# A change to a kernel

A Trainium2 kernel in Tile for eight cores. Each change is traced through the code before it is run; then its result is given, and at the end why.

## The inputs

From the reference program:

~~~python
D_MODEL = 1024
BATCH = 1
SEQ = 256
DEPTH = 2
GRID_W = 64
HEAD_DIM = 64
A_Q_HEADS = 8
A_KV_HEADS = 2
ROPE_THETA = 10000.0
Q_BLOCK = 128
B_HEADS = 4
WIN_R = 8
WIN_C = 16
C_HEADS = 4
CONV_K = 5
GDN_CHUNK = 64
N_EXPERTS = 32
N_GROUPS = 8
TOP_K = 2
D_EXPERT = 512
DN_ALPHA = (2 * DEPTH) ** 0.25
DN_BETA = (8 * DEPTH) ** -0.25
A_Q_W = A_Q_HEADS * HEAD_DIM
A_KV_W = A_KV_HEADS * HEAD_DIM
B_W = B_HEADS * HEAD_DIM
C_W = C_HEADS * HEAD_DIM
IN_SPLITS = (A_Q_W, A_KV_W, A_KV_W,
             B_W, B_W, B_W,
             C_W, C_W, C_W, C_W,
             C_HEADS, C_HEADS, C_HEADS, C_HEADS,
             3 * D_MODEL)
IN_VALUE_BLOCKS = (2, 5, 8)
D_IN = sum(IN_SPLITS)
kernel_name = "hybrid_gqa_natten_gdn_moe_deepnorm"
F32 = jnp.float32
~~~

The reference program's inputs, by name, type and shape, before any split over the cores:

~~~text
x: bfloat16 [1, 256, 1024]
ln0_g: bfloat16 [1024]
ln0_b: bfloat16 [1024]
w_in: bfloat16 [2, 1024, 5648]
q_norm_g: bfloat16 [2, 64]
k_norm_g: bfloat16 [2, 64]
na_rpb: bfloat16 [2, 4, 15, 31]
conv_w: bfloat16 [2, 5, 768]
A_log: bfloat16 [2, 2, 4]
dt_bias: bfloat16 [2, 2, 4]
gdn_norm_g: bfloat16 [2, 64]
w_branch_a: bfloat16 [2, 512, 1024]
w_branch_b: bfloat16 [2, 256, 1024]
w_branch_c: bfloat16 [2, 256, 1024]
w_out: bfloat16 [2, 1024, 1024]
ln1_g: bfloat16 [2, 1024]
ln1_b: bfloat16 [2, 1024]
w_router: bfloat16 [1024, 32]
router_bias: bfloat16 [32]
w1: bfloat16 [2, 32, 1024, 512]
w3: bfloat16 [2, 32, 1024, 512]
w2: bfloat16 [2, 32, 512, 1024]
ln2_g: bfloat16 [2, 1024]
ln2_b: bfloat16 [2, 1024]
~~~

## The kernel

This version passes the check below. Parts that the changes do not touch are left out, as marked.

~~~python
from contextlib import ExitStack
import numpy as np
import concourse.bass as bass
from concourse import mybir
F32 = mybir.dt.float32
F32R = mybir.dt.float32r
BF = mybir.dt.bfloat16
ACT = mybir.ActivationFunctionType
ALU = mybir.AluOpType
AX = mybir.AxisListType
MUL, ADD, SUB, MAX, MIN, EQ, GE, GT = (
    ALU.mult, ALU.add, ALU.subtract, ALU.max, ALU.min, ALU.is_equal, ALU.is_ge, ALU.is_gt,
)
ALPHA = 4.0 ** 0.25
NEG = -1.0e30
CAP = 64
GROUPS = [list(range(8))]
DUMP = None
NOSYNC = mybir.DependencyInfo(mybir.DependencyClass.NoSync, mybir.DependencyReason.DATA)
SYNC = mybir.DependencyInfo(mybir.DependencyClass.Sync, mybir.DependencyReason.DATA)
def input_shard_spec():
    all8 = ("core_a", "core_b", "hbm")
    return {
        "x": (None, all8, None),
        "na_rpb": (None, ("core_a", "core_b"), None, None),
        "A_log": (None, "hbm", ("core_a", "core_b")),
        "dt_bias": (None, "hbm", ("core_a", "core_b")),
        "w1": (None, all8, None, None),
        "w3": (None, all8, None, None),
        "w2": (None, all8, None, None),
    }
def _pack(c):
    offs, cols, o = {}, [], 0
    for k, v in c.items():
        v = np.asarray(v, np.float32)
        offs[k] = (o, v.shape[-1])
        o += v.shape[-1]
        cols.append(v)
    return offs, np.ascontiguousarray(np.concatenate(cols, -1))
# ... lines 40 to 110 left out
def kernel(tc, ins, outs):
    nc = tc.nc
    V, S, G, PE = nc.vector, nc.scalar, nc.gpsimd, nc.tensor
    dbg = {}
    with ExitStack() as st:
        cp = st.enter_context(tc.tile_pool(name="cp", bufs=1))
        wp = st.enter_context(tc.tile_pool(name="wp", bufs=1))
        ep = st.enter_context(tc.tile_pool(name="ep", bufs=8))
        wk = st.enter_context(tc.tile_pool(name="wk", bufs=1))
# ... lines 120 to 122 left out
        PB = {"mix": {"g": 3, "a": 2, "b": 1, "m": 2}, "moe": {"w": 4, "o": 2, "m": 2}}
        def PS(tag="m", dt=F32, kind=[None]):
            cnt[0] += 1
            return ppool[0].tile([128, 512 if dt != BF else 1024], dt, tag=tag, bufs=PB[phase[0]][tag], name=f"ps{tag}{cnt[0]}")
        phase = ["mix"]
        def T(shape, tag, dt=F32, pool=None):
            cnt[0] += 1
            return (pool or cur[0]).tile(shape, dt, tag=tag, name=f"{tag}_{cnt[0]}")
        def dump(n, ap):
            if DUMP is not None and (DUMP is True or n in DUMP):
                if ap.dtype == F32R:
                    ap = ap.bitcast(F32)
                d = nc.dram_tensor("dbg_" + n, list(ap.shape), ap.dtype)
                nc.sync.dma_start(out=d[:], in_=ap)
                dbg[n] = "dbg_" + n
        def mm(out, lhsT, rhs, start, stop, **kw):
            return PE.matmul(out, lhsT=lhsT, rhs=rhs, start=start, stop=stop, **kw)
        def f32(ap):
            return ap.bitcast(F32) if ap.dtype == F32R else ap
        gate = [None]
        def order(late, early):
            tc.add_manual_dep(late.ins, early.ins.name, NOSYNC, reason="order on one engine")
        def ldma(out, in_, eng=None):
            i = (eng or nc.sync).dma_start(out=out, in_=in_)
            if gate[0] is not None:
                tc.add_manual_dep(i.ins, gate[0].ins.name, SYNC, reason="load behind exchange")
            return i
# ... lines 150 to 156 left out
        def load_in(l):
            W = {}
# ... lines 159 to 198 left out
        def load_rpb(l, W):
            hk = T([64, 5, 64], "hk", BF, wp)
            rap = ins["na_rpb"][l, 0, bass.ds(podd * 2 + 4, 5), :]
            ldma(hk[:], bass.AP(rap.tensor, rap.offset - 48, [[1, 64], [31, 5], [1, 64]]))
            W["hk"] = hk
        def load_br(l):
            wbr = T([128, 8, 1024], "wbr", BF, wp)
            ldma(wbr[:, 0:4, :], ins["w_branch_a"][l].rearrange("(h p) n -> p h n", p=128))
            ldma(wbr[:, 4:6, :], ins["w_branch_b"][l].rearrange("(h p) n -> p h n", p=128))
            ldma(wbr[:, 6:8, :], ins["w_branch_c"][l].rearrange("(h p) n -> p h n", p=128))
            wo = T([128, 8, 1024], "wo", BF, wp)
            ldma(wo[:], ins["w_out"][l].rearrange("(k p) n -> p k n", p=128))
            return wbr, wo
        def load_ew(l, i):
            e, j = i // 3, i % 3
            if j < 2:
                a = T([128, 8, 512], "ew", BF, ep)
            else:
                a = T([128, 4, 1024], "ew", BF, ep)
            ldma(a[:], ins[("w1", "w3", "w2")[j]][l, e].rearrange("(k p) n -> p k n", p=128))
            return a
# ... lines 220 to 240 left out
        K = {}
# ... lines 242 to 254 left out
        lnp = {}
        def sigm3(src, dst, shape, tag, sl=slice(0, 128), lns=None, act=False, after=None):
            c = T([128] + shape[1:], tag)
            if act:
# ... lines 259 to 297 left out
        def hi_add(hs):
            def f(t, b):
                bb = b.unsqueeze(2).to_broadcast([128, 8, 32])
                V.tensor_tensor(hs[:, :, 0:32], t, bb, op=ADD)
                V.tensor_tensor(t, t, bb, op=ADD)
            return f
        def split(src, hs, eng=None):
            (V.tensor_copy if eng is None else eng)(hs[:, :, 0:32], src)
            return V.tensor_tensor(hs[:, :, 32:64], src, hs[:, :, 0:32], op=SUB)
        def exchange(pairs, src=None, **kw):
            if src is not None:
                pairs = [(pairs, src)]
            dsts = [d for d, _ in pairs]
            with tc.collective(replica_groups=GROUPS, shared_outs=dsts, sems=1) as cc:
                (recv,) = cc.sems
                inc = 0
                for d, s in pairs:
                    inc += cc.remote_dma_broadcast_einops(d, s, remote_sem=recv, **kw)
                cc.wait_inc(recv, inc, acquire=dsts)
        def open_ag():
            hag = T([128, 2, 8, 256], "hag", BF, wk)
            ces = ExitStack()
            cc = ces.enter_context(tc.collective(replica_groups=GROUPS, shared_outs=[hag[:]], sems=2))
            return hag, cc, ces
        def warm(src, n, tag="m"):
            ps = PS(tag)
            for _ in range(n):
                mm(ps[0:64, 0:src.shape[1]], src[:, 0:64], src, True, True)
# ... lines 326 to 374 left out
        def attend(scores, nt, va, tg, pt, rq=None):
            m = T([128, 2], "atm" + tg)
            V.tensor_reduce(m[:, 0:nt], scores, axis=AX.X, op=MAX, negate=True)
            P = T([128, nt, 256], "y2" + tg, F32R)
# ... lines 379 to 404 left out
            PT = T([128, nt * 256], "sA" + tg, F32R)
# ... lines 406 to 410 left out
        H = slice(64, 128)
        L = slice(0, 64)
# ... lines 413 to 415 left out
        for l in range(2):
            scope = ExitStack()
            phase[0] = "mix"
            cur[0] = scope.enter_context(tc.tile_pool(name=f"mix{l}", bufs=1, reuse_waits="tile"))
            ppool[0] = scope.enter_context(tc.tile_pool(name=f"pmix{l}", bufs=1, space=bass.MemoryType.PSUM, reuse_waits="tile"))
            W = Wn
            if l == 0:
                AG = open_ag()
# ... lines 424 to 444 left out
                def load_small():
                    for i, n in enumerate(("ln1_g", "ln1_b", "ln2_g", "ln2_b")):
                        ldma(vr1[16 * i:16 + 16 * i, :], ins[n].rearrange("l (k p) -> (l k) p", p=128))
                    ldma(wr[:], ins["w_router"].rearrange("(k p) n -> p k n", p=128))
                    ldma(rb[:], ins["router_bias"][:].partition_broadcast(128))
# ... lines 450 to 463 left out
            def zproj():
                pz = PS("m")
                for j in range(2):
                    for k in range(8):
                        mm(pz[:, j * 64:(j + 1) * 64], W["wz"][:, k, j * 128:(j + 1) * 128], hs[:, k, :], k == 0, k == 7)
                zv = T([128, 2, 32], "zv")
                V.tensor_reduce(zv[:], pz[:, 0:128].rearrange("p (h a t) -> p h t a", h=2, a=2), axis=AX.X, op=ADD)
                zs = T([128, 2, 32], "zs")
                sigm3(zv[:], zs[:], [128, 2, 32], "zc")
                V.tensor_tensor(zs[:], zs[:], zv[:], op=MUL)
                return zs
            if l:
                zs = zproj()
            def proj(out, w, c0, c1, after=None, nh=2):
                i = 0
                for hl in range(nh):
                    for k in range(8):
                        ins_ = mm(out, w[:, k, c0:c1], hag[:, hl, k, :], i == 0, i == 8 * nh - 1)
                        if after is not None and i == 4:
                            order(ins_, after)
                        i += 1
                return ins_
            pcv = PS("g")
            mark = proj(pcv[0:66, 0:256], W["wc"], 128, 194)
            pcq = PS("g")
            proj(pcq[:, 0:256], W["wc"], 0, 128)
            gate[0] = mark
            wbr, wo = load_br(l)
            EX = [load_ew(l, i) for i in range(4)]
            gate[0] = None
            xq = T([128, 2, 260], "xq", BF)
            xv = T([64, 260], "xv")
            G.memset(xq[:, :, 0:2], 0.0)
            G.memset(xq[:, :, 258:260], 0.0)
            G.memset(xv[:, 0:2], 0.0)
            G.memset(xv[:, 258:260], 0.0)
            with tc.high_priority():
                xg = T([128, 256], "xg")
                V.tensor_copy(xg[64:66, :], pcv[64:66, 0:256])
                S.copy(xv[:, 2:258], pcv[0:64, 0:256])
                pX = PS("a")
                for t in range(2):
                    mm(pX[:, 2 * t:2 * t + 2], xg[64:66, t * 128:(t + 1) * 128], K["ident"][64:66, 64:66], True, True)
                X2 = T([128, 2, 2], "X2")
                V.tensor_copy(X2[:], pX[:, 0:4].rearrange("p (t a) -> p t a", t=2))
                S.copy(xq[:, 0, 2:258], pcq[:, 0:256])
                V.tensor_tensor(xq[:, 1, 2:258], pcq[:, 0:256], xq[:, 0, 2:258], op=SUB)
            Yr = T([128, 8, 64], "Yr")
            YrC = T([128, 8, 32], "YrC")
            gr = T([128, 768], "wc", F32, wp)
            ces = ExitStack()
            cc = ces.enter_context(tc.collective(replica_groups=GROUPS, shared_outs=[Yr[:], YrC[:], gr[:]], sems=4))
            pqk = PS("m")
            for half in range(2):
                proj(pqk[:, half * 256:(half + 1) * 256], W["wq"], half * 128, (half + 1) * 128)
            Xa = T([128, 512], "Xa", F32)
            xac = S.copy(Xa[:], pqk[:])
            va = T([128, 2, 2, 128], "va", F32R)
            for tt in range(2):
                ps = PS("m")
                i = 0
                for hl in range(2):
                    for k in range(8):
                        mm(ps[:, 0:128], hag[:, hl, k, tt * 128:(tt + 1) * 128], W["wt"][:, k, :], i == 0, i == 15)
                        i += 1
                S.copy(va[:, :, tt, :].rearrange("p a (d c) -> p a d c", d=2),
                       ps[:, 0:128].rearrange("p (a c) -> p a c", a=2).unsqueeze(2).to_broadcast([128, 2, 2, 64]))
            hp = ExitStack()
            hp.enter_context(tc.high_priority())
            pyq = PS("g")
            for j in range(10):
                mm(pyq[:, 0:256], W["dq"][:, j % 5, :], xq[:, j // 5, j % 5:j % 5 + 256], j == 0, j == 9)
            sg1 = T([128, 256], "sg1")
            sigm3(pyq[:, 0:256], sg1[:], [128, 256], "sgc1")
            yq = T([128, 256], "yq")
            V.tensor_tensor(yq[:], pyq[:, 0:256], sg1[:], op=MUL)
            sq_ = T([128, 256], "sqq", F32R)
            S.activation(sq_[:], yq[:], ACT.Square)
            pn = PS("g")
            mm(pn[:, 0:256], blkr[:], sq_[:], True, True)
            S.activation(sg1[:], pn[:, 0:256], ACT.Ln, bias=K["e6"])
            S.activation(sg1[:], sg1[:], ACT.Exp, scale=-0.5, bias=K["lnq"])
            qkn = T([128, 256], "qkn", F32)
            V.tensor_tensor(qkn[:], yq[:], sg1[:], op=MUL)
            yc = T([64, 256], "yc")
            V.tensor_scalar(yc[:], xv[:, 0:256], W["cwq"][0:64, 1, 0:1], None, op0=MUL)
            for j in range(1, 5):
                V.scalar_tensor_tensor(yc[:], xv[:, j:j + 256], W["cwq"][0:64, 1, j:j + 1], yc[:], op0=MUL, op1=ADD)
            sg2 = T([64, 256], "sg2")
            sigm3(yc[:], sg2[:], [64, 256], "sgc2", slice(0, 64))
            yv = T([64, 256], "yv", F32)
            V.tensor_tensor(yv[:], yc[:], sg2[:], op=MUL)
            dump(f"qkn{l}", qkn[:]); dump(f"yv{l}", yv[:])
            V.tensor_scalar(X2[:, :, 1], X2[:, :, 1], W["dtb"][:], None, op0=ADD)
            la = T([128, 2, 2], "la")
            V.scalar_tensor_tensor(la[:], X2[:], -1.0, X2[:], op0=MUL, op1=MAX)
            S.activation(la[:], la[:], ACT.Exp, scale=-1.0)
            S.activation(la[:], la[:], ACT.Ln, bias=1.0)
            gl = T([128, 2, 2], "gl")
            V.scalar_tensor_tensor(gl[:, :, 0], X2[:, :, 1], 0.0, la[:, :, 1], op0=MAX, op1=ADD)
            V.tensor_scalar(gl[:, :, 0], gl[:, :, 0], W["nA"][:], None, op0=MUL)
            V.scalar_tensor_tensor(gl[:, :, 1], X2[:, :, 0], 0.0, la[:, :, 0], op0=MIN, op1=SUB)
            glh = T([128, 2, 2, 2], "glh", BF)
            V.tensor_copy(glh[:, 0], gl[:])
            V.tensor_tensor(glh[:, 1], gl[:], glh[:, 0], op=SUB)
            prow = PS("a")
            for t in range(2):
                o = t * 256
                for i in range(2):
                    mm(prow[:, o:o + 256], glh[:, i, t, 0:1].to_broadcast([128, 128]), ub2[:].rearrange("p a b -> p (a b)"), i == 0, False, skip_group_check=True)
                for i in range(2):
                    mm(prow[:, o:o + 128], glh[:, i, t, 1:2].to_broadcast([128, 128]), identb, False, i == 1, skip_group_check=True)
            rowv = prow[:].rearrange("p (t a c) -> p t a c", t=2, a=2)
            pc = PS("a")
            for i in range(2):
                mm(pc[:, 0:2], ub2[:, 0, :], glh[:, i, :, 0], i == 0, i == 1)
            for i in range(2):
                mm(pc[:, 2:4], blkb[:], glh[:, i, :, 0], i == 0, i == 1)
            for i in range(4):
                t = i % 2
                mm(pc[:, 4:8], glh[:, i // 2, t, 0:1].to_broadcast([128, 128]), smb[:, 4 * t:4 * t + 4], i == 0, i == 3)
            cc_ = T([128, 8], "cc")
            V.tensor_copy(cc_[:], pc[:, 0:8])
            gc, glast = cc_[:, 0:2], cc_[:, 2:4]
            cols = T([128, 5, 2], "cols")
            V.tensor_scalar(cols[:, 0, :], gc, -1.0, None, op0=MUL)
            V.tensor_tensor(cols[:, 1, :], gc, gl[:, :, 1], op=ADD)
            V.tensor_tensor(cols[:, 2, :], glast, gc, op=SUB)
            V.tensor_copy(cols[:, 3, :], gc)
            V.tensor_copy(cols[:, 4, :], gl[:, :, 1])
            ecol = T([128, 4, 2], "ecol")
            S.activation(ecol[:], cols[:, 1:5, :], ACT.Exp)
            beg, ekp, eg, bcol = ecol[:, 0, :], ecol[:, 1, :], ecol[:, 2, :], ecol[:, 3, :]
            egl = T([128, 4], "egl")
            S.activation(egl[:], cc_[:, 4:8], ACT.Exp)
            D = T([128, 2, 3, 128], "D")
            V.tensor_tensor(D[:, :, 0:2, :].rearrange("p t a c -> p t (a c)"), rowv.rearrange("p t a c -> p t (a c)"),
                            K["m2"].unsqueeze(1).to_broadcast([128, 2, 256]), op=ADD)
            V.scalar_tensor_tensor(D[:, :, 2, :], rowv[:, :, 1, :], -1.0, K["ms_lo"].unsqueeze(1).to_broadcast([128, 2, 128]), op0=MUL, op1=ADD)
            for t in range(2):
                S.activation(D[:, t, 0:2, :], D[:, t, 0:2, :], ACT.Exp, bias=cols[:, 0, t:t + 1])
                dex = S.activation(D[:, t, 2, :], D[:, t, 2, :], ACT.Exp, bias=cols[:, 1, t:t + 1])
            tc.add_manual_dep(xac.ins, dex.ins.name, NOSYNC, reason="keep the copy off the gate path")
            ek4 = T([128, 2, 4], "ek4")
            V.tensor_tensor(ek4[:], ekp.unsqueeze(2).to_broadcast([128, 2, 4]), K["smask"].rearrange("p (t s) -> p t s", t=2), op=MUL)
            dE = T([128, 2, 128], "dE", F32)
            for t in range(2):
                G.tensor_scalar(dE[:, t, :], K["ident"], eg[:, t:t + 1], None, op0=MUL)
            kn0 = T([64, 256], "kn0", F32)
            S.copy(kn0[:], qkn[H, :])
            pkk = PS("g")
            for t in range(2):
                cs = slice(t * 128, (t + 1) * 128)
                mm(pkk[:, cs], qkn[H, cs], qkn[H, cs], True, True)
            pt_ = PS("g")
            for t in range(2):
                mm(pt_[:, t * 128:(t + 1) * 128], qkn[:, t * 128:(t + 1) * 128], K["ident"], True, True)
            ptv = PS("g")
            for t in range(2):
                mm(ptv[:, t * 64:(t + 1) * 64], yv[:, t * 128:(t + 1) * 128], K["ident"][0:64, 0:64], True, True)
            kkv = pkk[:, 0:256].rearrange("p (t c) -> p t c", t=2)
            NM = T([128, 2, 2, 128], "NM2", F32)
            V.tensor_tensor(NM[:, :, 0, :], kkv, D[:, :, 0, :], op=MUL)
            V.tensor_tensor(NM[:, :, 1, :], kkv, D[:, :, 2, :], op=MUL)
            r = T([128, 2, 128], "rr", F32)
            kp = T([128, 2, 3, 64], "kp", F32)
            qn = T([128, 2, 128], "qn", F32)
            G.memset(qn[:, :, 64:128], 0.0)
            for t in range(2):
                qs, ks = pt_[:, t * 128:t * 128 + 64], pt_[:, t * 128 + 64:t * 128 + 128]
                S.activation(r[:, t, 0:64], ks, ACT.Copy, scale=beg[:, t:t + 1])
                S.activation(r[:, t, 64:128], ptv[:, t * 64:(t + 1) * 64], ACT.Copy, scale=bcol[:, t:t + 1])
            pqk2 = PS("g")
            for t in range(2):
                cs = slice(t * 128, (t + 1) * 128)
                mm(pqk2[:, cs], kn0[:, cs], qkn[L, cs], True, True)
            QKm = T([128, 2, 128], "QKm", F32)
            def late():
                for t in range(2):
                    qs, ks = pt_[:, t * 128:t * 128 + 64], pt_[:, t * 128 + 64:t * 128 + 128]
                    S.activation(qn[:, t, 0:64], qs, ACT.Copy, scale=-1.0)
                    V.tensor_tensor(kp[:, t], ks.unsqueeze(1).to_broadcast([128, 3, 64]),
                                    ek4[:, t, 0:3].unsqueeze(2).to_broadcast([128, 3, 64]), op=MUL)
                V.tensor_tensor(QKm[:], pqk2[:, 0:256].rearrange("p (t c) -> p t c", t=2), D[:, :, 1, :], op=MUL)
            rf = f32(r[:])
            for lev in range(6):
                NMp = NM
                if lev < 5:
                    pq = PS("g")
                    for t in range(2):
                        mm(pq[:, t * 256:t * 256 + 128], NMp[:, t, 1, :], NMp[:, t, 0, :], True, True)
                    if lev < 4:
                        for t in range(2):
                            mm(pq[:, t * 256 + 128:t * 256 + 256], NMp[:, t, 0, :], NMp[:, t, 1, :], True, True)
                    NM = T([128, 2, 2, 128], f"NM{(lev + 1) % 2}", F32R)
                    pqv = pq[:].rearrange("p (t a c) -> p t a c", t=2, a=2)
                    V.tensor_copy(NM[:, :, 0, :], pqv[:, :, 0, :])
                    if lev < 4:
                        S.copy(NM[:, :, 1, :], pqv[:, :, 1, :])
                pa = PS("g")
                for t in range(2):
                    mm(pa[:, t * 128:(t + 1) * 128], f32(NMp[:, t, 0, :]), r[:, t, :], True, True)
                V.tensor_tensor(r[:], rf, pa[:, 0:256].rearrange("p (t c) -> p t c", t=2), op=SUB if lev == 0 else ADD)
                if lev == 0:
                    late()
            dump(f"r{l}", r[:])
            po = PS("g")
            for t in range(2):
                mm(po[:, t * 128:(t + 1) * 128], qn[:, t, :], dE[:, t, :], t == 0, False, skip_group_check=True)
            pS0 = PS("b")
            for t in range(2):
                b0 = mm(pS0[0:64, 0:64], f32(kp[:, t, 0, :]), f32(r[:, t, 64:128]), t == 0, t == 1)
            pA = PS("g")
            for t in range(2):
                mm(pA[:, 64:192], r[:, t, :], kp[:, t, 1:3].rearrange("p s c -> p (s c)"), t == 0, t == 1)
            pS = PS("g")
            for s_ in (1, 2):
                for t in range(2):
                    mm(pS[0:64, s_ * 64:(s_ + 1) * 64], f32(kp[:, t, s_, :]), f32(r[:, t, 64:128]), s_ == 1 and t == 0, False, skip_group_check=True)
            St = T([64, 3, 3, 64], "St")
            AT = T([64, 2, 64], "AT")
            V.tensor_copy(St[:, 0, 0, :], pS0[0:64, 0:64])
            for s_ in (1, 2):
                V.scalar_tensor_tensor(AT[:, s_ - 1, :], K["ident"][0:64, 0:64], egl[0:64, s_:s_ + 1], pA[0:64, s_ * 64:(s_ + 1) * 64], op0=MUL, op1=SUB)
            for s_ in (1, 2):
                psl = pS[0:64, s_ * 64:(s_ + 1) * 64]
                mm(psl, AT[:, s_ - 1, :], St[:, s_ - 1, 0, :], False, True, skip_group_check=True)
                if s_ == 1:
                    V.tensor_copy(St[:, 1, 0, :], psl)
            nfg = K["nfg"][0:64, :].unsqueeze(2).to_broadcast([64, 2, 64])
            V.tensor_tensor(St[:, 2, 1:3, :], psl.unsqueeze(1).to_broadcast([64, 2, 64]), nfg, op=MUL)
            for s_ in range(2):
                G.tensor_tensor(St[:, s_, 1:3, :], St[:, s_, 0:1, :].to_broadcast([64, 2, 64]), nfg, op=MUL)
            for t in range(2):
                mm(po[:, t * 128:(t + 1) * 128], r[:, t, :], QKm[:, t, :], False, False, skip_group_check=True)
            QE = T([64, 256], "QE")
            S.copy(QE[:], po[0:64, 0:256])
            n_ = 0
            for c, s_, j in ((1, 0, 1), (2, 0, 2), (2, 1, 1), (1, 1, 2), (0, 2, 2), (3, 2, 1)):
                n_ += 1
                mm(po[H, c * 64:(c + 1) * 64], St[:, s_, j, :], QE[:, c * 64:(c + 1) * 64], False, n_ == 6, skip_group_check=True)
            YC = T([128, 8, 32], "Y")
            poc = po[H, 0:256].rearrange("p (s t) -> p s t", s=8)
            S.activation(YC[L], poc, ACT.Copy, scale=K["mC"][L, :])
            V.tensor_scalar(YC[H], poc, K["mC"][H, :], None, op0=MUL)
            hp.close()
            if l == 0:
                prep2(0, W)
            dump(f"Xa{l}", Xa[:])
            YAB = T([128, 8, 64], "YAB")
            bq = T([128, 128], "bq")
            bq0 = T([128, 128], "xg")
            V.tensor_scalar(bq0[H], f32(Xa[H, 0:128]), K["f0"][H, :], None, op0=MUL)
            V.scalar_tensor_tensor(bq[H], f32(Xa[H, 128:256]), K["f1"][H, :], bq0[H], op0=MUL, op1=ADD)
            pS2 = PS("b")
            mm(pS2[:, 0:256], bq[H], Xa[H, 256:512], True, True)
            sB = T([128, 256], "sg1")
            V.scalar_tensor_tensor(sB[:, 0:256], pS2[:, 0:256], 0.125,
                                   W["bias"][:].rearrange("p a b -> p (a b)"), op0=MUL, op1=ADD)
            py, _ = attend(sB[:, 0:256].unsqueeze(1), 1, va[:, 1], "b", "b")
            for i in range(2):
                V.tensor_scalar(YAB[:, 4 * i:4 * i + 4, 32:64], py[:, 0:128].rearrange("p (s t) -> p s t", s=4), K[f"mB{i}"], None, op0=MUL)
            sA = T([64, 512], "sA", F32R)
            S.activation(sA[:], f32(Xa[0:64, :]), ACT.Square)
            pn = PS("a")
            mm(pn[:, 0:256], blkr[0:64, :], sA[:, 256:512], True, True)
            for t in range(2):
                mm(pn[:, 256 + 2 * t:258 + 2 * t], sA[:, t * 128:(t + 1) * 128], blkr[0:64, 0:2], True, True)
            sI = T([64, 256], "sgc2")
            S.activation(sI[:], pn[0:64, 0:256], ACT.Ln, bias=K["e6"][0:64, :], scale=1.0 / 64)
            S.activation(sI[:], sI[:], ACT.Exp, scale=-0.5)
            rq = T([128, 2], "rq")
            S.activation(rq[:], pn[:, 256:260].rearrange("p (a b) -> p a b", b=2)[:, :, 0], ACT.Ln, bias=K["e6"], scale=1.0 / 64)
            S.activation(rq[:], rq[:], ACT.Exp, scale=-0.5)
            y0 = [T([64, 256], "sqq"), T([64, 256], "yc")]
            y1 = T([64, 512], "y1")
            y2 = T([64, 2, 256], "y2")
            V.stream_shuffle(y2[:].rearrange("p a b -> p (a b)"), Xa[0:64, :], [(i + 16) % 32 for i in range(32)])
            for i in (1, 0):
                G.tensor_tensor(y0[i][:], f32(Xa[0:64, i * 256:(i + 1) * 256]), W["cosg"][:, i * 256:(i + 1) * 256], op=MUL)
            for i in (1, 0):
                V.tensor_tensor(y2[:, i, :], y2[:, i, :], W["sing"][:, i * 256:(i + 1) * 256], op=MUL)
            for i in (1, 0):
                ysl = slice(i * 256, (i + 1) * 256)
                V.tensor_tensor(y0[1][:] if i else y1[:, ysl], y0[i][:], y2[:, i, :], op=ADD)
                if i:
                    V.tensor_tensor(y1[:, ysl], y0[1][:], sI[:], op=MUL)
            dump(f"qkA{l}", y1[:])
            pS_ = PS("a")
            for t in range(2):
                mm(pS_[:, t * 256:(t + 1) * 256], y1[:, t * 128:(t + 1) * 128], y1[:, 256:512], True, True)
            py, lastA = attend(pS_[:].rearrange("p (t k) -> p t k", t=2), 2, va[:, 0], "", "a", rq)
            V.tensor_scalar(YAB[:, :, 0:32], py[:, 0:256].rearrange("p (s t) -> p s t", s=8), K["mA"], None, op0=MUL)
            dump(f"YAB{l}", YAB[:])
            dump(f"YC{l}", YC[:])
            if l == 0:
                ps = PS("m", BF)
                PE.transpose(ps[:, 0:64], vr1[:, :], identb[0:64, 0:64])
                vt1 = T([128, 64], "vt1", F32, cp)
                V.tensor_copy(vt1[:], ps[:, 0:64])
                for i in range(2):
                    lnp[f"1{i}"] = (vt1[:, 8 * i:8 * i + 8], vt1[:, 16 + 8 * i:24 + 8 * i])
                    lnp[f"2{i}"] = (vt1[:, 32 + 8 * i:40 + 8 * i], vt1[:, 48 + 8 * i:56 + 8 * i])
                zs = zproj()
            V.tensor_scalar(zs[:], zs[:], W["gg"][:], None, op0=MUL)
            gt = T([128, 8, 64], "gt")
            gt2 = T([128, 8, 32], "xg")
            def gates(b, after=None, act_after=None):
                pg = PS("m")
                proj(pg[:, 0:256], W["wg"], b * 128, (b + 1) * 128, after, 2 - l)
                return sigm3(pg[:, 0:256].rearrange("p (s t) -> p s t", s=8), gt[:, :, b * 32:(b + 1) * 32] if b < 2 else gt2[:], [128, 8, 32], "gc", lns=K["lna"], act=True, after=act_after)
            s1, s2, s3, s4 = cc.sems
            a2a = "R p S f -> S p R f"
            grA = gr[:, 0:512].rearrange("p (r f) -> p r f", r=8)
            grB = gr[:, 512:768].rearrange("p (r f) -> p r f", r=8)
            n1 = cc.remote_dma_broadcast_einops(Yr[:], YAB[:], remote_sem=s1, rearrange=a2a)
            n2 = cc.remote_dma_broadcast_einops(YrC[:], YC[:], remote_sem=s2, rearrange=a2a)
            gates(0, b0)
            gates(1)
            n3 = cc.remote_dma_broadcast_einops(grA, gt[:], remote_sem=s3, rearrange=a2a)
            if l:
                gate[0] = gates(2)
                n4 = cc.remote_dma_broadcast_einops(grB, gt2[:], remote_sem=s4, rearrange=a2a)
                warm(YAB[:].rearrange("p a b -> p (a b)"), 2)
            cc.wait_inc(s1, n1, acquire=[Yr[:]])
            cc.wait_inc(s2, n2, acquire=[YrC[:]])
            ys = T([128, 8, 64], "qkn", BF)
            ya = T([128, 6, 32], "xq")
            Yp = Yr[:].rearrange("p (j q) f -> p j q f", q=2)
            V.tensor_tensor(ya[:, 0:4], Yp[:, :, 0, 0:32], Yp[:, :, 1, 0:32], op=ADD)
            V.tensor_reduce(ya[:, 4:6], Yr[:, :, 32:64].rearrange("p (j q) t -> p j t q", q=4), axis=AX.X, op=ADD)
            split(ya[:], ys[:, 0:6])
            with tc.high_priority():
                oc = T([128, 2, 32], "oc")
                V.tensor_reduce(oc[:], YrC[:].rearrange("p (j q) t -> p j t q", q=4), axis=AX.X, op=ADD)
                o2 = T([128, 2, 32], "o2", F32R)
                V.tensor_tensor(o2[:], oc[:], oc[:], op=MUL)
                pn = PS("g")
                mm(pn[:, 0:64], blkr[:], o2[:].rearrange("p a b -> p (a b)"), True, True)
                o3 = T([128, 2, 32], "o3")
                S.activation(o3[:], pn[:, 0:64].rearrange("p (a b) -> p a b", a=2), ACT.Ln, bias=K["e6"], scale=1.0 / 64)
                o3e = S.activation(o3[:], o3[:], ACT.Exp, scale=-0.5)
                ocz = T([128, 2, 32], "ocz")
                V.tensor_tensor(ocz[:], oc[:], zs[:], op=MUL)
            if l == 0:
                gate[0] = gates(2, act_after=o3e)
                n4 = cc.remote_dma_broadcast_einops(grB, gt2[:], remote_sem=s4, rearrange=a2a)
            cc.wait_inc(s3, n3, acquire=[grA])
            cc.wait_inc(s4, n4, acquire=[grB])
            ces.close()
            EX += [load_ew(l, i) for i in range(4, 8)]
            gate[0] = None
            pbr = [PS("a"), PS("a")]
            def branches(hf):
                p_ = pbr[hf]
                for b, (lo, hi) in enumerate(((0, 4), (4, 6))):
                    for dt in range(4):
                        d_ = (hf * 4 + dt) * 128
                        for s_ in range(lo, hi):
                            for hl in range(2):
                                mm(p_[:, b * 128 + dt * 32:b * 128 + (dt + 1) * 32], wbr[:, s_, d_:d_ + 128], ys[:, s_, hl * 32:hl * 32 + 32],
                                        s_ == lo and hl == 0, s_ == hi - 1 and hl == 1)
            branches(0)
            with tc.high_priority():
                V.tensor_tensor(ocz[:], ocz[:], o3[:], op=MUL)
                split(ocz[:], ys[:, 6:8])
                dump(f"ys{l}", ys[:])
                pbc = [PS("g"), PS("g")]
                def branch_c(hf):
                    for dt in range(4):
                        for s_ in (6, 7):
                            d_ = (hf * 4 + dt) * 128
                            mm(pbc[hf][:, dt * 64:(dt + 1) * 64], wbr[:, s_, d_:d_ + 128], ys[:, s_, :], s_ == 6, s_ == 7)
                branch_c(0)
            branches(1)
            branch_c(1)
            warm(ys[:].rearrange("p a b -> p (a b)"), 4 if l == 0 else 2)
            ms = []
            for hf in range(2):
                ks = slice(hf * 4, hf * 4 + 4)
                ab = T([128, 2, 4, 32], ("sg1", "yq")[hf])
                bc = T([128, 4, 32], ("xv", "sg2")[hf])
                m_ = T([128, 4, 64], f"sgc{hf + 1}", BF)
                with tc.high_priority():
                    abm = V.tensor_tensor(ab[:], pbr[hf][:, 0:256].rearrange("p (b k t) -> p b k t", b=2, k=4),
                                    grA[:, ks, :].rearrange("p k (b t) -> p b k t", b=2), op=MUL)
                    V.tensor_tensor(ab[:, 0], ab[:, 0], ab[:, 1], op=ADD)
                    V.tensor_reduce(bc[:], pbc[hf][:, 0:256].rearrange("p (k a t) -> p k t a", k=4, a=2), axis=AX.X, op=ADD)
                    V.tensor_tensor(bc[:], bc[:], grB[:, ks, :], op=MUL)
                    V.tensor_tensor(bc[:], bc[:], ab[:, 0], op=ADD)
                    if hf:
                        order(abm, spl)
                    spl = split(bc[:], m_, S.copy)
                ms.append(m_)
            pw = [PS("g"), PS("m")]
            for hf in range(2):
                for dt in range(4):
                    mm(pw[hf][:, dt * 64:(dt + 1) * 64], identb, hs[:, hf * 4 + dt, :], dt == 0, False, skip_group_check=True)
            for kh in range(2):
                for dt in range(8):
                    for k in range(4):
                        mm(pw[dt // 4][:, (dt % 4) * 64:(dt % 4 + 1) * 64], wo[:, kh * 4 + k, dt * 128:(dt + 1) * 128], ms[kh][:, k, :],
                           False, kh == 1 and k == 3 and dt % 4 == 3, skip_group_check=True)
            zz = T([128, 8, 32], "zz", F32, wk)
            for hf in range(2):
                V.tensor_reduce(zz[:, hf * 4:hf * 4 + 4], pw[hf][:, 0:256].rearrange("p (k a t) -> p k t a", k=4, a=2), axis=AX.X, op=ADD)
            h1 = T([128, 8, 32], "h1", F32, wk)
            ln_d(zz, lnp[f"1{l}"], h1[:], "g", K["e5h"])
            dump(f"h1{l}", h1[:])
            scope.close()
            phase[0] = "moe"
            cur[0] = scope.enter_context(tc.tile_pool(name=f"moe{l}", bufs=1, reuse_waits="tile"))
            ppool[0] = scope.enter_context(tc.tile_pool(name=f"pmoe{l}", bufs=1, space=bass.MemoryType.PSUM, reuse_waits="tile"))
            h1a = T([128, 2, 2048], "h1a", BF)
            cA = T([128, 2, 36], "cA")
            ces = ExitStack()
            cc = ces.enter_context(tc.collective(replica_groups=GROUPS, shared_outs=[h1a[:], cA[:]], sems=3))
            h1s = T([128, 8, 64], "h1s", BF)
            split(h1[:], h1s)
            pl = PS()
            i = 0
            for hl in range(2):
# ... lines 886 to 919 left out
            NH = 2 if l == 0 else 1
# ... lines 921 to 941 left out
            pk = PS()
            mark = mm(pk[:, 0:2], ustrb, gmA[:, :, bass.ds(pid_pe, 1)].rearrange("p q o -> p (q o)"), True, False, skip_group_check=True)
            mm(pk[:, 1:2], onesb[:], gmA[:, 0, bass.ds(pid_pe, 1)], False, True, skip_group_check=True)
            rk = T([128, 2], "rk")
            V.tensor_copy(rk[:], pk[:, 0:2])
# ... lines 947 to 958 left out
            YD = F32 if l == 0 else BF
# ... lines 960 to 963 left out
            HR = 64 * NH
            cm = T([128, 2, 4], "cm")
            def chunk(c, first):
# ... lines 967 to 989 left out
                def up_mm(e):
                    pa_, pb_ = PS("w"), PS("w")
                    for w_, p_ in ((EX[3 * e], pa_), (EX[3 * e + 1], pb_)):
                        for f in range(4):
                            for k in range(8):
                                for hl in range(NH):
                                    mm(p_[:, f * 64:(f + 1) * 64], w_[:, k, f * 128:(f + 1) * 128], xsel[:, k, hl, :],
                                       k == 0 and hl == 0, k == 7 and hl == NH - 1)
                    return pa_, pb_
# ... lines 999 to 1015 left out
                def down(e):
                    for n in range(2):
                        for f in range(4):
                            mm(po2[n][0:HR, :], hds[e][:, f].rearrange("p a b -> p (a b)"), EX[3 * e + 2][:, f, n * 512:(n + 1) * 512],
                               e == 0 and f == 0, e == 3 and f == 3)
# ... lines 1021 to 1036 left out
                PT = T([128, 8, 2, 16], "PT2", BF)
# ... lines 1038 to 1051 left out
                for d2 in range(4):
                    pz_ = PS("w")
                    for dd in range(2):
                        dt = d2 * 2 + dd
                        mm(pz_[:, dd * 256:(dd + 1) * 256], yh[0:HR, dt * 128:(dt + 1) * 128], PTf[0:HR], True, NH == 1)
                        if NH == 2:
                            mm(pz_[:, dd * 256:(dd + 1) * 256], yl[:, dt * 128:(dt + 1) * 128], PTf, False, True)
                    dst = ysend[:, d2 // 2, :, d2 % 2 * 2:d2 % 2 * 2 + 2, :].rearrange("p s d t -> p d s t")
                    src = pz_[:].rearrange("p (d s t) -> p d s t", d=2, s=8)
# ... lines 1061 to 1069 left out
            with tc.If(nreg > CAP):
                EX[:] = [load_ew(l, i) for i in range(12)]
                chunk(1, False)
                with tc.If(nreg > 2 * CAP):
                    EX[:] = [load_ew(l, i) for i in range(12)]
                    chunk(2, False)
                    with tc.If(nreg > 3 * CAP):
                        EX[:] = [load_ew(l, i) for i in range(12)]
                        chunk(3, False)
            s12 = cc.sems
            ns = [cc.remote_dma_broadcast_einops(yr[:, i], ysend[:, i].rearrange("p s d t -> p s (d t)"), remote_sem=s12[i],
# ... lines 1081 to 1084 left out
            if l == 0:
                AG = open_ag()
# ... lines 1087 to 1105 left out
                def last(t, b):
                    for i in range(2):
                        ks = slice(4 * i, 4 * i + 4)
                        V.tensor_tensor(hbs[i][:], t[:, ks], b[:, ks].unsqueeze(2).to_broadcast([128, 4, 32]), op=ADD)
# ... lines 1110 to 1131 left out
~~~

## The check

Each version is built for the chip and then run in the instruction-level simulator with its race detector on. The run must end, and the outputs must be finite and agree with the reference within bounds. A version can fail by a data race, a semaphore race, a deadlock, NaN or inf, wrong values, a read of memory that it has not written, or a refusal by the build. The simulator fills memory that was never written with NaN and refuses most reads of bytes that still belong to an earlier tile. Tile gives a tile its slot at its first write; tiles of one tag take their slots in the order in which the code first writes them, while other ready work may be reordered; a deadlock over slots is found when the kernel is built. The race detector takes semaphore waits and drains, with what follows from them, as order. Queue order serves between TensorE's matmuls and transposes, except in the row-tile case below; on another engine it does not order a compute instruction's write after an earlier compute instruction's read, whatever the distance. It also counts as data races, when nothing orders them, two engines on one PSUM bank and 32-partition quadrant, reads included; two matmuls from different row tiles of one tiling mode into one bank and quadrant; and two Pool instructions in which different Q7 cores both read or both write the same 16 partitions, the cores being counted from each operand's start partition. A wait on an engine's compute instruction covers its earlier compute instructions. Most reads of SBUF or PSUM bytes last written under another tensor's name are refused, padding included.

## Change 1, to the kernel above

~~~diff
--- before.py
+++ after.py
@@ -670,19 +670,18 @@
             po = PS("g")
             for t in range(2):
                 mm(po[:, t * 128:(t + 1) * 128], qn[:, t, :], dE[:, t, :], t == 0, False, skip_group_check=True)
-            pS0 = PS("b")
-            for t in range(2):
-                b0 = mm(pS0[0:64, 0:64], f32(kp[:, t, 0, :]), f32(r[:, t, 64:128]), t == 0, t == 1)
             pA = PS("g")
             for t in range(2):
-                mm(pA[:, 64:192], r[:, t, :], kp[:, t, 1:3].rearrange("p s c -> p (s c)"), t == 0, t == 1)
+                b0 = mm(pA[0:64, 0:64], f32(kp[:, t, 0, :]), f32(r[:, t, 64:128]), t == 0, False, skip_group_check=True)
+            for t in range(2):
+                mm(pA[:, 64:192], r[:, t, :], kp[:, t, 1:3].rearrange("p s c -> p (s c)"), False, t == 1, skip_group_check=True)
             pS = PS("g")
             for s_ in (1, 2):
                 for t in range(2):
                     mm(pS[0:64, s_ * 64:(s_ + 1) * 64], f32(kp[:, t, s_, :]), f32(r[:, t, 64:128]), s_ == 1 and t == 0, False, skip_group_check=True)
             St = T([64, 3, 3, 64], "St")
             AT = T([64, 2, 64], "AT")
-            V.tensor_copy(St[:, 0, 0, :], pS0[0:64, 0:64])
+            V.tensor_copy(St[:, 0, 0, :], pA[0:64, 0:64])
             for s_ in (1, 2):
                 V.scalar_tensor_tensor(AT[:, s_ - 1, :], K["ident"][0:64, 0:64], egl[0:64, s_:s_ + 1], pA[0:64, s_ * 64:(s_ + 1) * 64], op0=MUL, op1=SUB)
             for s_ in (1, 2):
~~~

### Trace

1. The diff, in order.
 - `pS0 = PS("b")` and its two matmuls go, so tag "b" loses one tile.
 - `pA` (tag "g") gains two matmuls onto `pA[0:64, 0:64]`, the first with `start` at t=0. `b0` now names the second of them.
 - The wide matmuls onto `pA[:, 64:192]` change from `t == 0` to `False` as start.
 - The copy into `St[:, 0, 0, :]` reads `pA[0:64, 0:64]`.

2. Operands and shapes. `kp[:, t, 0, :]` is [128,64] stationary and `r[:, t, 64:128]` is [128,64] moving, giving 64 partitions by 64 columns, as in the removed lines. Columns 0:64 and 64:192 total 192 of 512 fp32, one bank. Every contraction spans 128 partitions, so no second row tile enters. Legal.

3. Tag "b", one slot. The later printed user is `pS2 = PS("b")`, and `attend` receives "b" as an argument, its body partly left out. Removing an earlier tenant takes away one release and adds no demand. `gates(0, b0)` orders a later TensorE instruction behind `b0`, which still precedes it. Closed.

4. Tag "g", three slots. The tile sequence stays ..., `pq`(lev 4), `pa`(lev 4), `pa`(lev 5), `po`, `pA`, `pS`. Counts and first-write order are unchanged, and `pA` needs only the final `r` and `kp`. No slot cycle arises.

5. Does the DVE copy collide with TensorE in the now shared bank? The copy of `pA[0:64, 0:64]` follows all four `pA` matmuls in code, and same-bank pairs of two engines within a tensor are serialized. The next readers are the two `scalar_tensor_tensor` lines, also on VectorE. No later matmul writes `pA`. Closed, at the cost of the copy standing behind the wide matmuls.

6. Written bits, partitions 0:64. The t=0 narrow matmul has start, output 64 partitions: the Trainium skill's PSUM page states that a first matmul clears the bits of the whole 2 KiB bank over only the 32-partition quadrants it writes. So quadrants 0 and 1 are cleared across all 512 columns, and columns 0:64 are set. At t=1 the narrow matmul adds there: correct. Wide t=0 finds columns 64:192 clear in quadrants 0 and 1 and overwrites; wide t=1 adds. The values that `AT` and `St` read are right.

7. Written bits, partitions 64:128. `r[:, t, :]` has 128 columns, so the wide output covers quadrants 2 and 3. Does anything clear them for this tile? The narrow start stops at partition 63, and both wide matmuls now have start `False`. Nothing does; the bits there are what the slot's former tile left.

8. Which former tile? Counting from `pcv` as 0 gives `pq` lev 4 = 16, `pa` lev 4 = 17, `pa` lev 5 = 18, `po` = 19, `pA` = 20. With three slots, `pA` likely inherits number 17, `pa` of level 4. Were the lev-5 slot taken instead, its matmuls have the same form: `mm(pa[:, t * 128:(t + 1) * 128], ..., True, True)`. At t=0 it sets columns 0:128; at t=1 start clears the bank over all four quadrants, then sets 128:256. So on quadrants 2 and 3, columns 64:128 are clear and 128:256 set.

9. Wide t=0 therefore overwrites columns 64:128 on partitions 64:128, but in columns 128:192 it adds onto bytes last written under `pa`. An accumulate takes in the old content, which is a read of another tile's data. The flag `skip_group_check=True` concerns the group check and clears no bits.

10. Does it reach an output? All reads of `pA` are `pA[0:64, ...]`; partitions 64:127 are never read. The stale numbers are finite, so neither wrong values nor NaN follow. What remains is the accumulation's own read of `pa`'s bytes, which the check refuses under its other-name rule.

11. `pS` next to it starts and continues on 0:64 only, and `po` starts with 128 columns of `qn`, covering all quadrants. Neither has this mismatch.

12. Weighing: arithmetic, bank order and slots hold. The one fault is the wide t=0 matmul, which accumulates into quadrants 2 and 3 where no start of this tile acted. It should recur on each layer whenever a level's `pa` held the slot, which step 8 makes the expected case. The forecast is a refused read of an earlier tile's bytes; the remaining chance of passing lies in those partitions being unread, should the accumulation not count as a read.

Verdict before the run: it reads memory that it has not written, or goes out of bounds (chance of passing: 38 in 100).

### Result

The version read memory that it had not written, or went out of bounds.

~~~text
concourse.bass_interp.WorkerFailure: Worker process crashed during simulation: 1 (exit code 1), 2 (exit code 1), 3 (exit code 1), 4 (exit code 1), 5 (exit code 1), 6 (exit code 1), 7 (exit code 1), 8 (exit code 1)
Worker 1 raised RuntimeError: Attempt to read data for psum tensor psg116_593 (id: 32) accessed memory that's potentially conflicting with
- psg113_582 (line 126, id: 29)
(The other workers' errors are in this exception's `raised`, and on stderr.)
~~~

## Trying a fix

Steps 7 to 9 found this: `psg116_593` (id 32) is `pA`, and `psg113_582` (id 29, tile call at line 126) is level 4's `pa`, three "g" tiles earlier. A repair can start `pA` on all four quadrants; issuing the 128-partition wide pair first does so.

~~~diff
--- before.py
+++ after.py
@@ -673,7 +673,7 @@
             pA = PS("g")
             for t in range(2):
-                b0 = mm(pA[0:64, 0:64], f32(kp[:, t, 0, :]), f32(r[:, t, 64:128]), t == 0, False, skip_group_check=True)
-            for t in range(2):
-                mm(pA[:, 64:192], r[:, t, :], kp[:, t, 1:3].rearrange("p s c -> p (s c)"), False, t == 1, skip_group_check=True)
+                mm(pA[:, 64:192], r[:, t, :], kp[:, t, 1:3].rearrange("p s c -> p (s c)"), t == 0, False, skip_group_check=True)
+            for t in range(2):
+                b0 = mm(pA[0:64, 0:64], f32(kp[:, t, 0, :]), f32(r[:, t, 64:128]), False, t == 1, skip_group_check=True)
             pS = PS("g")
             for s_ in (1, 2):
~~~

The wide start clears the bank's bits on every quadrant and sets columns 64:192. The narrow pair then finds columns 0:64 clear, overwrites at t=0 and adds at t=1, as `pS` does for its second column block. Slots and tile counts stay, and `b0` still precedes `gates(0, b0)`. The remaining risk is a second fault hidden by the early stop, such as a slot effect of the missing "b" tile; it looks small. Chance of passing: 91 in 100.

The patched version passed the check.

The run confirms that, with the wide pair first, nothing more is refused in this block; the patched version was not run on a chip. The patch cures the fault: the wide start covers all four quadrants before any matmul adds on `pA`. The shared bank and the freed "b" tile stay; only the narrow pair's place ahead of the wide pair is given up. The printed code shows no other place to mend.

## Why change 1 failed

The rule that decides the case is in the Trainium skill's PSUM page: a first matmul clears written bits over the whole 2 KiB bank, but only in the 32-partition quadrants it writes. Before the change, `t == 0` as start on the wide matmul protected these lines. On a chip, the failing version would leave stale sums only in unread partitions, since every reader takes `pA[0:64, ...]` (not run on a chip).

The trace in hindsight. The forecast was right, and by the right cause. Step 7 decided it, and the counts in steps 8 and 9 hold. The result settles the doubt left in step 12, "should the accumulation not count as a read": it does count, although partitions 64-127 are never read out. The slot assignment in step 8 was an expectation, which the message's ids and name counters bear out. The patched version passed with the same tiles and with only the order of the two pairs and their flags changed, which agrees with steps 3 to 5 on slots and bank order. Recurrence on the other layer, as step 12 expects, was not seen, since the failing run ended at its first refusal.

To carry over. When matmuls of different partition extents are merged into one PSUM bank with a single start, check that the starting matmul writes every quadrant that the later ones write; otherwise the later ones accumulate on the previous tile's bytes there wherever its written bits are still set, and the check refuses this even if nothing reads those partitions.
